# A change to a kernel

A Trainium2 kernel in raw Bass. Each change is traced through the code before it is run; then its result is given, and at the end why.

## The inputs

From the reference program:

~~~python
D_MODEL = 1024
BATCH = 1
SEQ = 256
DEPTH = 2
GRID_W = 64
A_HEADS = 4
A_DH = 64
B_HEADS = 8
B_DH = 64
NA_MAX_ROWS = 8
NA_COLS = 16
T5_BUCKETS = 32
T5_MAX_DIST = 128
Q_BLOCK = 128
C_HEADS = 4
C_DK = 128
C_DV = 256
C_GATE_RANK = 16
C_GATE_NORM = 16.0
C_CHUNK = 64
N_GROUPS = 4
EXP_PER_GROUP = 8
N_EXPERTS = N_GROUPS * EXP_PER_GROUP
TOP_K_IN_GROUP = 2
D_EXPERT = 512
EPS = 1e-6
MIX_WIDTH = A_HEADS * 2 * A_DH + B_HEADS * B_DH
EV_IN = 3 * A_HEADS * 2 * A_DH + 3 * B_HEADS * B_DH
OD_SIZES = (C_HEADS * C_DK, C_HEADS * C_DK, C_HEADS * C_DV, C_HEADS * C_DV, C_GATE_RANK, C_GATE_RANK)
OD_IN = sum(OD_SIZES)
N_EVEN = (DEPTH + 1) // 2
N_ODD = DEPTH // 2
kernel_name = "hybrid_diffattn_natten_gla_hmoe"
_drawn_inputs = setup_inputs
def setup_inputs(seed: int = 0) -> dict:
    key = jax.random.key(seed)
    ks = jax.random.split(key, 26)
    nrm = lambda k, shape, scale: jax.random.normal(k, shape, jnp.float32) * scale
    gain = lambda k, shape: 1.0 + nrm(k, shape, 0.02)
    return {
        'x': nrm(ks[0], (BATCH, SEQ, D_MODEL), 1.0),
        't5_bias': nrm(ks[1], (T5_BUCKETS, A_HEADS), 0.5),
        'norm_mix': gain(ks[2], (DEPTH, D_MODEL)),
        'norm_ffn': gain(ks[3], (DEPTH, D_MODEL)),
        'norm_final': gain(ks[4], (D_MODEL,)),
        'ev_w_in': nrm(ks[5], (N_EVEN, D_MODEL, EV_IN), D_MODEL ** -0.5),
        'ev_lambda': nrm(ks[6], (N_EVEN, 4, A_DH), 0.1),
        'ev_subln': gain(ks[7], (N_EVEN, 2 * A_DH)),
        'ev_rpb': nrm(ks[8], (N_EVEN, B_HEADS, 2 * NA_MAX_ROWS - 1, 2 * NA_COLS - 1), 0.5),
        'ev_w_out': nrm(ks[9], (N_EVEN, MIX_WIDTH, D_MODEL), MIX_WIDTH ** -0.5),
        'od_w_in': nrm(ks[10], (N_ODD, D_MODEL, OD_IN), D_MODEL ** -0.5),
        'od_w_gk_fwd': nrm(ks[11], (N_ODD, C_GATE_RANK, C_HEADS * C_DK), C_GATE_RANK ** -0.5),
        'od_b_gk_fwd': nrm(ks[12], (N_ODD, C_HEADS * C_DK), 0.1),
        'od_w_gk_bwd': nrm(ks[13], (N_ODD, C_GATE_RANK, C_HEADS * C_DK), C_GATE_RANK ** -0.5),
        'od_b_gk_bwd': nrm(ks[14], (N_ODD, C_HEADS * C_DK), 0.1),
        'od_out_norm': gain(ks[15], (N_ODD, C_DV)),
        'od_w_out': nrm(ks[16], (N_ODD, C_HEADS * C_DV, D_MODEL), (C_HEADS * C_DV) ** -0.5),
        'moe_w_grp': nrm(ks[17], (DEPTH, D_MODEL, N_GROUPS), D_MODEL ** -0.5),
        'moe_b_grp': nrm(ks[18], (DEPTH, N_GROUPS), 0.01),
        'moe_w_exp': nrm(ks[19], (DEPTH, D_MODEL, N_EXPERTS), D_MODEL ** -0.5),
        'moe_b_exp': nrm(ks[20], (DEPTH, N_EXPERTS), 0.01),
        'moe_w_gate': nrm(ks[21], (DEPTH, N_EXPERTS, D_MODEL, D_EXPERT), D_MODEL ** -0.5),
        'moe_w_up': nrm(ks[22], (DEPTH, N_EXPERTS, D_MODEL, D_EXPERT), D_MODEL ** -0.5),
        'moe_w_down': nrm(ks[23], (DEPTH, N_EXPERTS, D_EXPERT, D_MODEL), D_EXPERT ** -0.5),
    }
def setup_inputs(seed=0):
    import zlib
    import numpy as np
    out = dict(_drawn_inputs(seed))
    spreads = {}
    factors = {'norm_final': 2.869, 'od_b_gk_fwd': 2.71, 'od_out_norm': 3.193, 'moe_b_exp': 3.342}
    for name, (base, spread) in spreads.items():
        noise = np.random.default_rng([zlib.crc32(name.encode()), seed]).standard_normal(out[name].shape)
        drawn = base * np.exp(spread * noise) if base else spread * noise
        out[name] = __import__('jax').numpy.asarray(drawn.astype(out[name].dtype))
    for name, factor in factors.items():
        out[name] = (out[name] * factor).astype(out[name].dtype)
    return out
~~~

## The kernel

This version passes the check below. Parts that the changes do not touch are left out, as marked.

~~~python
from contextlib import ExitStack
import math
import concourse.bass as bass
import numpy as np
from concourse import mybir
OUTS = ["out"]
P = 128
F32 = mybir.dt.float32
I32 = mybir.dt.int32
ALU = mybir.AluOpType
ACT = mybir.ActivationFunctionType
AX_X = mybir.AxisListType.X
SEQ, D = 256, 1024
TILES = SEQ // P
KT = D // P
EPS = 1e-6
HALF = 512
# ... lines 18 to 21 left out
ROWS = SEQ // GRID_W
# ... lines 23 to 25 left out
C_HEADS, C_DK, C_DV, C_RANK, C_CHUNK = 4, 128, 256, 16, 64
# ... lines 27 to 49 left out
UNIT = 8 * HALF
IN_UNITS = 6
LOW = 2 * UNIT
ARENA = 4 * UNIT + LOW
SCRATCH = 1024
PARAMS = 5 * KT + 75
C_IDENT, C_TRIF, C_TRIB, C_RANKU, C_ONES, C_IOTA, C_CMASK, C_FALL, C_END = np.cumsum(
    [0, 128, 128, 128, 128, 1, 64, 256, 4]).tolist()
COL_UNITS = ((0, 1, 3, 4), (0, 1))
EDGE, MIDDLE = 24, 8
EDGE_Q = EDGE * ROWS
BLOCK_W = 16
# ... lines 62 to 81 left out
def query_order():
    parts = []
# ... lines 84 to 89 left out
    half, exact = T5_BUCKETS // 2, T5_BUCKETS // 4
# ... lines 91 to 95 left out
    at = P - 1 + np.arange(3 * P)[None, :] - np.arange(P)[:, None]
    return np.ascontiguousarray(np.asarray(t5_bias)[bucket[at]].transpose(0, 2, 1))
def window_bias(rpb):
    keys = column_order().reshape(4, 4 * BLOCK_W)
# ... lines 100 to 103 left out
        for rows, blocks in ((slice(0, EDGE_Q), (2 * t, 2 * t + 1)), (slice(EDGE_Q, P), (2, 1))):
# ... lines 105 to 112 left out
def parameters(a):
# ... lines 114 to 117 left out
    parts = [blocks(mix[0]), blocks(ffn[0]), blocks(mix[1]), blocks(ffn[1]),
             np.broadcast_to(bias, (P, 72)), np.asarray(a["od_out_norm"]).reshape(2, P).T, np.asarray(a["ev_subln"]).reshape(1, P).T,
             blocks(a["norm_final"])]
    return np.ascontiguousarray(np.concatenate(parts, axis=1))
# ... lines 122 to 125 left out
        units.append(u.transpose((1, 2, 0, 3) if c in columns else (1, 0, 2, 3)).reshape(P, UNIT))
# ... lines 127 to 131 left out
    for m, at in enumerate((0, 32)):
# ... lines 133 to 142 left out
def build(nc, A, out):
    ctx = ExitStack()
    with ctx:
        def sb(name, shape, dt=F32):
            return ctx.enter_context(nc.sbuf_tensor("sb_" + name, shape, dt))
        def sem(name):
            return ctx.enter_context(nc.semaphore(name))
        ctx.enter_context(nc.allow_non_contiguous_dma(reason="small strided constants"))
        x = sb("x", [P, TILES, D])
        hn = sb("hn", [P, TILES, D])
# ... lines 153 to 156 left out
        weights = sb("weights", [P, IN_UNITS * UNIT + ARENA])
# ... lines 158 to 160 left out
        psum = ctx.enter_context(nc.psum_tensor("psum", [P, 8, HALF], F32))
        unit = [weights[:, u * UNIT:(u + 1) * UNIT] for u in range(IN_UNITS + 3)]
        SLOT = {"gate": 0, "up": 3, "down": 6}
        arena = weights[:, IN_UNITS * UNIT:]
        held = arena[:, 3 * UNIT:4 * UNIT]
        held_down = arena[:, 4 * UNIT:5 * UNIT]
        used = [0]
# ... lines 168 to 173 left out
        before = cst[:, C_RANKU:C_RANKU + 128]
# ... lines 175 to 187 left out
        rrms = tiny(10)
# ... lines 189 to 200 left out
        used[0] = 0
        qkT = carve(16 * SEQ).rearrange("p (b t) -> p b t", b=16)
        V0 = carve(TILES * D).rearrange("p (t n) -> p t n", t=TILES)
# ... lines 204 to 206 left out
        at = used[0]
        block_scratch = [arena[:, at:at + 2 * D]]
        row_sums = [arena[:, at + 2 * D:at + 4 * D]]
        parts = [arena[:, at + 4 * D:at + 4 * D + 3 * SEQ]]
# ... lines 211 to 224 left out
        used[0] = 5 * UNIT
# ... lines 226 to 228 left out
        used[0] = 0
# ... lines 230 to 233 left out
        V1 = carve(TILES * D).rearrange("p (t n) -> p t n", t=TILES)
        sg1 = carve(TILES * D).rearrange("p (t n) -> p t n", t=TILES)
        GATE_ROW = 32
        gT = carve(SEQ)
        ep = carve(C_HEADS * 2 * SEQ).rearrange("p (h m t) -> p h m t", h=C_HEADS, m=2)
        lgtmp = ep.rearrange("p h m t -> p (h m t)").rearrange("p (c n) -> p c n", c=4)
        en = carve(C_HEADS * 2 * SEQ).rearrange("p (h m t) -> p h m t", h=C_HEADS, m=2)
        assert used[0] >= 3 * UNIT
        wgk = carve(HALF)
# ... lines 243 to 252 stand in the diff
        o1 = hn
        lastg = tiny(2 * C_HEADS * 4).rearrange("p (m h c) -> p m h c", m=2, h=C_HEADS)
        used[0] = 5 * UNIT
        hsel = hT
        sel = carve(TILES * GROUP_SLOTS).rearrange("p (t s) -> p t s", t=TILES)
        hid = carve(HALF)
        up_rows = arena[:, used[0]:used[0] + UNIT // 2]
# ... lines 260 to 265 stand in the diff
        rt_oh = carve(TILES * 4).rearrange("p (t c) -> p t c", t=TILES)
        rt_top = carve(TILES * 8).rearrange("p (t c) -> p t c", t=TILES)
# ... lines 268 to 285 left out
        in_full = [sem(f"in_full{c}") for c in range(IN_UNITS)]
# ... lines 287 to 313 left out
        inv_done = sem("inv_done")
# ... lines 315 to 321 left out
        proj_psum = sem("proj_psum")
        block_sums, product_psum = sem("block_sums"), sem("product_psum")
        part_read, block_done = sem("part_read"), sem("block_done")
        proj0_done = sem("proj0_done")
# ... lines 326 to 332 left out
        proj1_done, sg_done = sem("proj1_done"), sem("sg_done")
# ... lines 334 to 375 left out
        GATHER_BANKS = (7, 5, 6, 7)
        PAIR_GATHER_BANKS = (7, 5, 6, 4)
# ... lines 378 to 386 left out
            return 4 * n + n // 2
        def x_blocks(t, r):
# ... lines 389 to 408 stand in the diff
            at = (2 * (h % 2) + t) * P
            return psum[:, 6 + h // 2, at:at + P]
# ... lines 411 to 427 left out
        block = ctx.enter_context(nc.Block())
        @block.sync
        def _(sp):
            rows_free = ((mixT_done, 2), (mixT_done, 6))
            arena_free = ((o_psum, 8 + B_PAIRS), (mixT_done, 2 + 4))
            def mixer_weights(layer):
                for c in range(IN_UNITS):
                    if layer == 1:
                        sp.wait_ge(main.used[KINDS[c // 3]], ROUNDS)
# ... lines 437 to 549 left out
            for layer in range(2):
# ... lines 551 to 557 left out
                with sp.If(extra > 0):
                    for kind in KINDS:
                        sp.wait_ge(main.used[kind], layer * ROUNDS + HEAVY_ROUND + 1)
# ... lines 561 to 564 left out
                    for kind in KINDS:
                        sp.wait_ge(more.used[kind], (past + extra) * ROUNDS + 1)
# ... lines 567 to 578 left out
        def _(gp):
            gp.memset(warm, 1.0).then_inc(gp_done, 1)
            gp.memset(dif[:, 0, 0:P], 0.0).then_inc(gp_done, 1)
            def made(ins, count):
                ins.then_inc(block_sums, 1)
                gp.wait_ge(block_sums, count)
            def sum_rows(layer, before):
                gp.wait_ge(hT_done, stages(2 * layer) + 4)
                s1, s2, s3, s4 = (row_sum(layer, i) for i in range(4))
                made(gp.tensor_tensor(s1, token_block(1, 0), token_block(1, 1), ALU.add), before + 1)
                made(gp.tensor_tensor(s2, s1, token_block(0, 0), ALU.subtract), before + 2)
                made(gp.tensor_tensor(s3, token_block(0, 0), token_block(1, 0), ALU.subtract), before + 3)
                made(gp.tensor_tensor(s4, token_block(0, 1), s2, ALU.subtract), before + 4)
# ... lines 592 to 608 stand in the diff
                gp.tensor_tensor(wr[:, l], wr[:, l], gain[:, 2 * l + 1].unsqueeze(2).to_broadcast([P, KT, 36]),
                                 ALU.mult).then_inc(wr_scaled, 1)
            gp.wait_ge(wr_scaled, 2)
            for t in range(TILES):
                rows = slice(64 * (1 - t), 64 * (2 - t))
                gp.wait_ge(proj0_done, 9 + t)
                if t:
                    gp.wait_ge(mid_done, t)
                gp.tensor_copy(Vmid[rows], V0[rows, t, HALF:D]).then_inc(mid_done, 1)
# ... lines 618 to 625 stand in the diff
        def _(act):
            act.dma_start(lead[:, 0:PARAMS + P], A["lead"]).then_inc(lead_loaded, 16)
            act.wait_ge(gp_done, 1)
# ... lines 629 to 657 left out
            def square_roots(n, t):
                i = TILES * n + t
                act.wait_ge(ms_done, i + 1)
                if n % 2 and t:
                    act.wait_ge(sumsq_done, stages(n) + 5)
                    nc.scalar.activation(rms[:, i:i + 1], sumsq_last[:, n // 2:n // 2 + 1], ACT.Sqrt,
                                         bias=ms_part[:, i:i + 1], scale=1.0 / D).then_inc(rms_done, 1)
                    return
                nc.scalar.activation(rms[:, i:i + 1], rms[:, i:i + 1], ACT.Sqrt).then_inc(rms_done, 1)
            def take_part(w, i):
                layer = BY_BLOCKS[w][0]
                act.wait_ge(product_psum, 6 * w + (1, 3, 4)[i])
# ... lines 670 to 679 stand in the diff
                for j in range(KT):
                    nc.scalar.activation(hTc[:, j].rearrange("p (c r w) -> p c r w", r=ROWS, w=BLOCK_W),
                                         hT[:, j].rearrange("p (r c w) -> p c r w", r=ROWS, w=BLOCK_W),
                                         ACT.Copy).then_inc(hTc_done, 1)
                for i in range(3):
                    take_part(0, i)
# ... lines 686 to 706 left out
                def turned(u):
# ... lines 708 to 710 left out
                    nc.scalar.activation(prT[:, u % 2], psum[:, 4 + u % 2, 0:SEQ], ACT.Copy).then_inc(prT_done, 1)
# ... lines 712 to 739 left out
            def mixer1():
# ... lines 741 to 743 left out
                for c in range(4):
                    act.wait_ge(labs_done, c + 1)
                    nc.scalar.activation(lgtmp[:, c], lgtmp[:, c], ACT.Exp, scale=-1.0).then_inc(lexp_done, 1)
# ... lines 747 to 749 left out
                for h in range(C_HEADS):
# ... lines 751 to 753 left out
                    nc.scalar.activation(en[:, h], b, ACT.Exp, scale=-1.0).then_inc(exp_done, 1)
                    if h >= C_HEADS - 2:
                        take_part(1, h - (C_HEADS - 2))
                take_part(1, 2)
                for i in range(3):
                    take_part(2, i)
                def keys(h):
                    act.wait_ge(prT_psum, 12 + h + 1)
                    nc.scalar.activation(ktok[:, h % 2].rearrange("p t m n -> p (t m n)"), psum[:, 3],
                                         ACT.Copy).then_inc(prT_done, 1)
                def squares(h):
                    act.wait_ge(o1_psum, h + 1)
                    for t in range(TILES):
                        nc.scalar.activation(o1[:, t, h * C_DV:(h + 1) * C_DV],
                                             psum[:, 6 + h % 2, t * C_DV:(t + 1) * C_DV], ACT.Square,
                                             accum_out=oss1[:, 4 * t + h:4 * t + h + 1]).then_inc(oss_done, 1)
                def roots(i):
# ... lines 771 to 787 stand in the diff
                squares(C_HEADS - 1)
                roots(2)
            def gates_turned(s, group, rows):
                act.wait_ge(s.gselT_psum, group + 1)
                n_t = HALF if rows == ROUND_SLOTS else SEQ
                nc.scalar.activation(gselT.rearrange("p h t -> p (h t)")[0:rows, 0:n_t], psum[0:rows, 7, 0:n_t],
                                     ACT.Copy).then_inc(s.gselT_done, 1)
            def expert_round(s, n, group=None, rows=ROUND_SLOTS, first=False):
                act.wait_ge(s.used["gate"], n + (1 + s.started))
                nc.scalar.activation(hid[0:rows], psum[0:rows, 0], ACT.Silu).then_inc(s.silu_done, 1)
# ... lines 798 to 800 left out
                nc.scalar.activation(hidT[:, 0:FT * rows], psum[:, 4, 0:FT * rows], ACT.Copy).then_inc(s.hidT_done, 1)
                act.wait_ge(s.y0_psum, n + 1)
                nc.scalar.activation(ysel[0:rows, 0:HALF], psum[0:rows, 2], ACT.Copy).then_inc(s.y0_done, 1)
# ... lines 804 to 840 left out
        def _(dve):
# ... lines 842 to 848 left out
            def mean_square(n, t):
# ... lines 850 to 852 left out
                part, last = ms_part[:, i:i + 1], sumsq[:, first + 1:first + 2]
# ... lines 854 to 856 left out
                dst = part if n % 2 and t else rms[:, i:i + 1]
                nc.vector.scalar_tensor_tensor(out=dst, in0=last, scalar=1.0 / D, in1=part, op0=ALU.mult, op1=ALU.add
                                               ).then_inc(ms_done, 1)
            def inverse_root(n, t):
# ... lines 861 to 863 left out
                if n in (0, 2):
                    ins.then_inc(inv_done, 1)
                    dve.wait_ge(inv_done, n + t + 1)
# ... lines 867 to 889 left out
                    inverse(n, t)
            def take_block(w, i):
# ... lines 892 to 905 stand in the diff
                    nc.vector.tensor_scalar(dst, bank, by, None, ALU.mult).then_inc(block_done, 1)
            def take_inv_row(layer):
                dve.wait_ge(inv_psum, layer + 1)
                chained(nc.vector.tensor_copy(inv_row[layer], psum[:, 6, 0:SEQ]))
            def mixer0():
                def projected(i):
                    dve.wait_ge(proj_psum, i + 1)
                    c, half = i // 2, i % 2
                    bank = psum[:, i % 2]
                    if c == 5:
                        nc.vector.tensor_scalar(V0[:, half, HALF:D], bank, rrmsB[:, half:half + 1], None, ALU.mult
                                                ).then_inc(proj0_done, 1)
                    elif c == 4:
                        raw = bank.rearrange("p (k r i h w) -> p k h r i w", k=2, r=ROWS, i=2, h=2)
                        inv = inv_row[0].rearrange("p (r i h w) -> p h r i w", r=ROWS, i=2, h=2)
                        for k in range(2):
                            dst = qkT[:, 12 + 2 * half + k, :].rearrange("p (h i r w) -> p h r i w", h=2, i=2, r=ROWS)
                            for h in range(2):
                                ins = nc.vector.tensor_tensor(dst[:, h], raw[:, k, h], inv[:, h], ALU.mult)
                        ins.then_inc(proj0_done, 1)
                    elif c == 3:
                        raw = bank.rearrange("p (b r w) -> p b r w", b=2, r=ROWS)
                        inv = inv_row_q.rearrange("p (r w) -> p r w", r=ROWS)
                        for at, cols in QUERY_PARTS:
                            n = ROWS * (cols.stop - cols.start)
                            dst = qkT[:, 8 + 2 * half:10 + 2 * half, at:at + n].rearrange("p b (r w) -> p b r w", r=ROWS)
                            by = inv[:, :, cols].unsqueeze(1).to_broadcast([P, 2, ROWS, cols.stop - cols.start])
                            ins = nc.vector.tensor_tensor(dst, raw[:, :, :, cols], by, ALU.mult)
                        ins.then_inc(proj0_done, 1)
# ... lines 935 to 998 left out
                def placed_B(v):
                    dve.wait_ge(o_psum, 8 + v + 1)
                    o = psum[:, PAIR_BANKS[v], 0:SEQ].rearrange("p (t q) -> p t q", t=TILES)
                    dst = mixT[:, 4 + v].rearrange("p (r w) -> p r w", r=ROWS)
# ... lines 1003 to 1031 left out
                scale = oms[:, 8:16].rearrange("p (t h) -> p h t", t=TILES)
# ... lines 1033 to 1081 left out
            def mixer1():
# ... lines 1083 to 1091 left out
                def projected(i):
                    dve.wait_ge(proj_psum, 2 * IN_UNITS + i + 1)
                    bank = psum[:, i % 2]
                    dst = (qT, kT)[i // 2][:, 2 * (i % 2):2 * (i % 2) + 2, :]
# ... lines 1096 to 1112 left out
                for m, last in ((0, C_CHUNK - 1), (1, 0)):
                    src = ep[:, :, m, :].rearrange("p h (c i) -> p h c i", i=C_CHUNK)[:, :, :, last]
                    dst = lastg[:, m]
# ... lines 1116 to 1130 left out
                def masked(h):
                    dve.wait_ge(sc_psum, 12 + h + 1)
                    mask = cmask.unsqueeze(1).to_broadcast([P, 2, 2, P])
                    a4 = att.rearrange("p (t m i) -> p t m i", t=2, m=2)
                    nc.vector.tensor_tensor(a4, psum[:, 2].rearrange("p (t m i) -> p t m i", t=2, m=2),
                                            mask, ALU.min).then_inc(sc_read, 1)
                    dve.wait_ge(sc_read, 12 + h + 1)
                    for t in range(TILES):
                        chained(nc.vector.scalar_tensor_tensor(out=a4[:, t], in0=cmask, scalar=-1.0, in1=a4[:, t],
                                                               op0=ALU.mult, op1=ALU.max))
                    nc.vector.tensor_tensor(attm[:, h % 3].rearrange("p (t i) -> p t i", t=2), a4[:, :, 0],
                                            a4[:, :, 1], ALU.add).then_inc(att_done, 1)
                def states(h, step):
                    dve.wait_ge(u_psum, 3 * h + step + 1)
                    for m in range(2):
                        c = step if m == 0 else 3 - step
                        u = psum[:, 4 + m, 0:C_DV]
                        e = lastg[:, m, h, c:c + 1]
                        dst = state[:, h % 2, m, step]
                        if step == 0:
                            nc.vector.tensor_scalar(dst, u, e, None, ALU.mult).then_inc(u_read, 1)
                        else:
                            nc.vector.tensor_tensor(dst, u, state[:, h % 2, m, step - 1], ALU.add
                                                    ).then_inc(u_read, 1)
                    dve.wait_ge(u_read, 6 * h + 2 * step + 2)
                    if step:
                        for m in range(2):
                            c = step if m == 0 else 3 - step
                            dst = state[:, h % 2, m, step]
                            nc.vector.tensor_scalar(dst, dst, lastg[:, m, h, c:c + 1], None, ALU.mult
                                                    ).then_inc(state_done, 1)
                        dve.wait_ge(state_done, 4 * h + 2 * step)
# ... lines 1163 to 1169 stand in the diff
                def mean_squares(i):
                    dve.wait_ge(oss_done, 8 + 2 * OUT_HEADS[i].stop)
                    nc.vector.tensor_scalar(head_values(orr1, i), head_values(oss1, i), 1.0 / C_DV, EPS,
                                            ALU.mult, ALU.add).then_inc(oms_done, 1)
                def divided(i):
# ... lines 1175 to 1178 left out
                    o4 = o1.rearrange("p t (h n) -> p t h n", h=C_HEADS)[:, :, hs]
                    nc.vector.tensor_tensor(o4, o4, head_values(oss1, i).unsqueeze(3).to_broadcast(
                        [P, TILES, hs.stop - hs.start, C_DV]), ALU.mult).then_inc(o1_done, 1)
                def turned(r):
                    dve.wait_ge(mixT_psum, 2 + r + 1)
                    nc.vector.tensor_tensor(mixT[:, 2 * r:2 * r + 2, :],
                                            psum[:, r].rearrange("p (v t) -> p v t", v=2),
# ... lines 1186 to 1199 stand in the diff
                mean_squares(1)
                divided(1)
                for r in range(C_HEADS - 1):
                    turned(r)
                gated(C_HEADS - 1)
# ... lines 1205 to 1505 left out
        def _(pe):
            def mm(o, l, r, start, stop):
                return nc.tensor.matmul(o, l, r, start=start, stop=stop, skip_group_check=True)
# ... lines 1509 to 1561 left out
            def plain_tokens(j, i):
# ... lines 1563 to 1567 left out
            def project(layer, c, i, group, step, by_token, free=None):
                if c == layer == i == 0:
                    pe.wait_ge(first_full[step], 16)
                elif i == step == 0 or (c == layer == step == 0):
                    pe.wait_ge(in_full[c], 16 * (layer + 1))
                if step == 0 and free:
                    pe.wait_ge(*free)
                if by_token:
                    w = unit[c].rearrange("p (j n) -> p j n", j=KT)
                    for j in range(4 * step, 4 * step + 4):
                        ins = mm(psum[:, group % 2], by_token(j, i), w[:, j, :], j == 0, j == KT - 1)
                else:
                    w = unit[c].rearrange("p (b j n) -> p b j n", b=4, j=KT)
                    for j in range(KT):
                        if layer == c == i == step == 0 and j == 4:
                            pe.wait_ge(hT_done, 4)
                        ins = mm(psum[:, group % 2, step * SEQ:(step + 1) * SEQ], w[:, 2 * i + step, j], hT[:, j, :],
# ... lines 1585 to 1621 stand in the diff
                for i, (t, half) in enumerate(OUT_ORDER):
                    if i == 2:
# ... lines 1624 to 1647 left out
            def mixer0():
                def project0(g, step):
                    c = g // 2
                    free = None
                    if 2 <= g < 4:
                        free = (proj0_done, g - 1)
                    elif g == 6:
                        free = (block_done, 3)
                    elif g > 6:
                        free = (proj0_done, g - 3)
# ... lines 1658 to 1695 left out
                def values(u):
# ... lines 1697 to 1753 left out
            def mixer1():
                def project1(g, step):
# ... lines 1756 to 1768 stand in the diff
                    mm(psum[:, 2 + c], gT[rows, t * P:(t + 1) * P], wgk[rows, :], True, True).then_inc(lx_psum, 1)
                def scores(h):
# ... lines 1771 to 1785 left out
                def chunk_kv(h, step):
                    if step == 0:
                        pe.wait_ge(prT_done, 12 + h + 1)
                    if h or step:
                        pe.wait_ge(u_read, 6 * h + 2 * step)
# ... lines 1791 to 1827 left out
                for h in range(C_HEADS):
                    for m in range(2):
                        for t in range(TILES):
                            ins = mm(psum[:, 4 + h, m * SEQ + t * P:m * SEQ + (t + 1) * P],
                                     lg[:, 2 * t + m, h * P:(h + 1) * P], tri[m], True, True)
                    ins.then_inc(cum_psum, 1)
# ... lines 1834 to 1868 stand in the diff
                        b, t = 2 * r + i // 2, i % 2
                        ins = nc.tensor.transpose(psum[:, r, i * P:(i + 1) * P], o1[:, t, b * P:(b + 1) * P], ident)
                    ins.then_inc(mixT_psum, 1)
                for r in range(C_HEADS - 1):
                    turn_o1(r)
                project_out(1, range(8), {2 * r: (mixT_done, 2 + r + 1) for r in range(C_HEADS)},
                            6, lambda: turn_o1(C_HEADS - 1))
            def route(layer):
# ... lines 1877 to 1880 left out
                mm(psum[:, 0, 32:64], ones, rt_M[:, 0], True, False).then_inc(rank_psum, 1)
# ... lines 1882 to 1891 left out
                mm(psum[:, 0, 32:64], before, rt_M[:, 1], False, True).then_inc(rank_psum, 1)
                mm(psum[:, 2, 64:96], ones, rt_M[:, 1], False, True).then_inc(rank_psum, 1)
# ... lines 1894 to 1913 left out
            def gather_pair(s, gn, after, b, k):
                if b == 0:
                    pe.wait_ge(s.early_sel, 2 * k + 2 if s is main else k + 1)
                bank = PAIR_GATHER_BANKS[b]
# ... lines 1918 to 1927 left out
            def gather_round(s, gn, after, h):
                pe.wait_ge(s.sel_done, gn * 2 + 1)
                for b in range(2):
                    bank = GATHER_BANKS[2 * h + b]
# ... lines 1932 to 2173 left out
~~~

## The check

Each version is built for the chip and then run in the instruction-level simulator with its race detector on. The run must end, and the outputs must be finite and agree with the reference within bounds. A version can fail by a data race, a semaphore race, a deadlock, NaN or inf, wrong values, a read of memory that it has not written, or a refusal by the build. The simulator fills memory that was never written with NaN and refuses most reads of bytes that still belong to an earlier tile.

## Change 1, to the kernel above

~~~diff
--- before.py
+++ after.py
@@ -243,10 +243,11 @@
         wgf = carve(KT * (GATE_ROW + C_RANK)).rearrange("p (j c) -> p j c", j=KT)
         assert used[0] <= 4 * UNIT
         inv_row.append(carve(SEQ))
+        second_sums = arena[:, used[0]:used[0] + 2 * D]
         att = carve(HALF)
         attm = carve(3 * SEQ).rearrange("p (b n) -> p b n", b=3)
         ktok = carve(2 * HALF).rearrange("p (b t m n) -> p b t m n", b=2, t=2, m=2)
-        block_scratch.append(arena[:, used[0]:used[0] + 2 * D])
+        block_scratch += [arena[:, used[0]:used[0] + 2 * D], second_sums]
         parts.append(arena[:, used[0] + 2 * D:used[0] + 2 * D + 3 * SEQ])
         state = carve(2 * 2 * 3 * C_DV).rearrange("p (b m c n) -> p b m c n", b=2, m=2, c=3)
         row_sums.append(carve(4 * HALF))
@@ -260,6 +261,7 @@
         gselT = carve(2 * SEQ).rearrange("p (h t) -> p h t", h=2)
         ysel = carve(D)
         hidT = carve(HALF)
+        parts.append(arena[:, used[0]:used[0] + 3 * SEQ])
         rt_logit = carve(TILES * 36).rearrange("p (t c) -> p t c", t=TILES)
         rt_a = carve(TILES * 32).rearrange("p (t c) -> p t c", t=TILES)
         rt_b = carve(TILES * 32).rearrange("p (t c) -> p t c", t=TILES)
@@ -389,20 +391,31 @@
             if (t, r) == (1, 0):
                 return hid.rearrange("p (j t) -> p j t", j=4)
             return hT[:, 4 * r:4 * r + 4, t * P:(t + 1) * P]
-        BY_BLOCKS = ((0, 2), (1, 2), (1, 3))
-        BLOCK_BANKS = ((2, 0), (0, 1), (1, 0))
+        BY_BLOCKS = ((0, 2), (1, 2), (1, 3), (1, 4), (1, 5))
+        GATES = 3
+        BLOCK_BANKS = ((2, 0), (0, 1), (1, 0), (0, 1), (1, 0))
+        SUM_MADE = (dict(t2=6, t3=7, t4=8), dict(t2=14, t3=15, t4=23), dict(t2=17, t3=18, t4=24),
+                    dict(t3=19, t2=20, t1=25, t4=26), dict(t3=21, t2=22, t1=27, t4=28))
+        def blocks_before(w):
+            return 4 * min(w, GATES) + 3 * max(w - GATES, 0)
         def token_block(t, kh):
             return hT[:, 4 * kh:4 * kh + 4, t * P:(t + 1) * P]
         def weight_block(c, kh, n):
             return unit[c].rearrange("p (j n) -> p j n", j=KT)[:, 4 * kh:4 * kh + 4, n * SEQ:(n + 1) * SEQ]
         def row_sum(layer, i):
             return row_sums[layer][:, i * HALF:(i + 1) * HALF].rearrange("p (j t) -> p j t", j=4)
-        def weight_sum(layer, i):
-            return block_scratch[layer][:, i * D:(i + 1) * D].rearrange("p (j n) -> p j n", j=4)
-        def part(layer, i):
-            return parts[layer][:, i * SEQ:(i + 1) * SEQ]
-        def sums_made(w, i):
-            return 4 * (BY_BLOCKS[w][0] + 1) + 4 * w + i
+        def weight_sum(w, i):
+            if w < GATES:
+                return block_scratch[w][:, i * D:(i + 1) * D].rearrange("p (j n) -> p j n", j=4)
+            return (sg1[:, 1, :], hn[:, :, SEQ:3 * SEQ])[w - GATES]
+        def sum_column(w, j):
+            if w < GATES:
+                return weight_sum(w, 1)[:, j]
+            if w == GATES:
+                return sg1[:, 1, j * SEQ:(j + 1) * SEQ]
+            return hn[:, j // 2, (1 + j % 2) * SEQ:(2 + j % 2) * SEQ]
+        def part(w, i):
+            return parts[(0, 1, 1, 2, 2)[w]][:, i * SEQ:(i + 1) * SEQ]
         PROJ_UNITS = 12
         PAIR_BANKS = (2, 3, 0, 1)
         def head_A(h, t):
@@ -592,17 +605,38 @@
             def sum_weights(w):
                 layer, c = BY_BLOCKS[w]
                 b11, b12, b21, b22 = (weight_block(c, kh, n) for kh in range(2) for n in range(2))
-                t1, t2 = (weight_sum(layer, i) for i in range(2))
+                t1, t2 = (weight_sum(w, i) for i in range(2))
                 gp.wait_ge(in_full[c], 16 * (layer + 1))
-                if w == 2:
-                    gp.wait_ge(product_psum, 6 * (w - 1) + 4)
-                made(gp.tensor_tensor(t1, b12, b11, ALU.subtract), sums_made(w, 1))
-                made(gp.tensor_tensor(t2, b22, t1, ALU.subtract), sums_made(w, 2))
-                made(gp.tensor_tensor(b12, b22, b12, ALU.subtract), sums_made(w, 3))
+                made(gp.tensor_tensor(t1, b12, b11, ALU.subtract), SUM_MADE[w]["t2"] - 1)
+                made(gp.tensor_tensor(t2, b22, t1, ALU.subtract), SUM_MADE[w]["t2"])
+                made(gp.tensor_tensor(b12, b22, b12, ALU.subtract), SUM_MADE[w]["t3"])
+            def sum_last(w):
+                c = BY_BLOCKS[w][1]
+                b21, t2 = weight_block(c, 1, 0), weight_sum(w, 1)
                 gp.wait_ge(product_psum, 6 * w + 2)
-                made(gp.tensor_tensor(b21, b21, t2, ALU.subtract), sums_made(w, 4))
+                made(gp.tensor_tensor(b21, b21, t2, ALU.subtract), SUM_MADE[w]["t4"])
+            def gate_blocks(w, kh, n):
+                block = weight_block(BY_BLOCKS[w][1], kh, n)
+                return block if w == GATES else block.rearrange("p (a b) n -> p a b n", a=2)
+            def gate_sum(w):
+                t2 = weight_sum(w, 1)
+                return t2.rearrange("p (j n) -> p j n", j=4) if w == GATES else t2.rearrange("p a (b n) -> p a b n", b=2)
+            def sum_gates(w):
+                b11, b12, b22 = gate_blocks(w, 0, 0), gate_blocks(w, 0, 1), gate_blocks(w, 1, 1)
+                gp.wait_ge(in_full[BY_BLOCKS[w][1]], 16 * 2)
+                if w > GATES:
+                    gp.wait_ge(inv_done, 4)
+                made(gp.tensor_tensor(b12, b22, b12, ALU.subtract), SUM_MADE[w]["t3"])
+                made(gp.tensor_tensor(gate_sum(w), b12, b11, ALU.add), SUM_MADE[w]["t2"])
+            def sum_gates_last(w):
+                b11, b21, b22 = gate_blocks(w, 0, 0), gate_blocks(w, 1, 0), gate_blocks(w, 1, 1)
+                gp.wait_ge(product_psum, 6 * w + 1)
+                made(gp.tensor_tensor(b11, b22, gate_sum(w), ALU.subtract), SUM_MADE[w]["t1"])
+                gp.wait_ge(product_psum, 6 * w + 2)
+                made(gp.tensor_tensor(b21, b21, gate_sum(w), ALU.subtract), SUM_MADE[w]["t4"])
             sum_rows(0, 0)
             sum_weights(0)
+            sum_last(0)
             gp.wait_ge(lead_loaded, 16)
             gp.wait_ge(cst_loaded, 2 * 16)
             for l in range(2):
@@ -618,8 +652,14 @@
             for layer in range(2):
                 if layer:
                     sum_rows(1, 8)
-                    sum_weights(1)
-                    sum_weights(2)
+                    for w in (1, 2):
+                        sum_weights(w)
+                    for w in (3, 4):
+                        sum_gates(w)
+                    for w in (1, 2):
+                        sum_last(w)
+                    for w in (3, 4):
+                        sum_gates_last(w)
                 gp.wait_ge(up_quarter_used, 3 * layer + 2)
                 gp.memset(moe_sum[:, :, :], 0.0).then_inc(sum_cleared, 1)
         @block.scalar
@@ -670,10 +710,10 @@
                 if i == 0:
                     act.wait_ge(inv_done, 2 * layer + 2)
                     if w:
-                        act.wait_ge(block_done, 4 * w)
+                        act.wait_ge(block_done, blocks_before(w))
                 n = TILES * 2 * layer + (0, 0, 1)[i]
                 bank = BLOCK_BANKS[w][(0, 0, 1)[i]]
-                nc.scalar.activation(part(layer, i), psum[:, bank, 0:SEQ], ACT.Copy, scale=rrms[:, n:n + 1]
+                nc.scalar.activation(part(w, i), psum[:, bank, 0:SEQ], ACT.Copy, scale=rrms[:, n:n + 1]
                                      ).then_inc(part_read, 1)
             def mixer0():
                 act.wait_ge(hT_done, 4)
@@ -771,17 +811,37 @@
                     act.wait_ge(oms_done, 1 + i + 1)
                     r = head_values(orr1, i)
                     nc.scalar.activation(r, r, ACT.Sqrt).then_inc(orms_done, 1)
+                def gate_row(w):
+                    act.wait_ge(block_done, blocks_before(w) + 3)
+                    g = sg1[:, 0, (w - GATES) * HALF:(w - GATES + 1) * HALF]
+                    nc.scalar.activation(g, g, ACT.Silu).then_inc(sg_done, 1)
+                def gate_block(w):
+                    act.wait_ge(block_done, blocks_before(w) + 2)
+                    g = sg1[:, 1, (w - GATES) * HALF + SEQ:(w - GATES + 1) * HALF]
+                    nc.scalar.activation(g, g, ACT.Silu).then_inc(sg_done, 1)
+                def gate_last(w):
+                    act.wait_ge(proj_psum, 2 * IN_UNITS + 2 * BY_BLOCKS[w][1] + 2)
+                    i = 2 * TILES + 1
+                    at = (w - GATES) * HALF
+                    nc.scalar.activation(sg1[:, 1, at:at + SEQ], psum[:, BLOCK_BANKS[w][0], 0:SEQ], ACT.Silu,
+                                         scale=rrms[:, i:i + 1]).then_inc(sg_done, 1)
                 keys(0)
-                for h in range(C_HEADS):
-                    half, t = h // 2, h % 2
-                    act.wait_ge(proj_psum, 2 * IN_UNITS + 9 + h)
-                    i = 2 * TILES + t
-                    nc.scalar.activation(sg1[:, t, half * HALF:(half + 1) * HALF], psum[:, h % 2],
-                                         ACT.Silu, scale=rrms[:, i:i + 1]).then_inc(sg_done, 1)
-                    if h + 1 < C_HEADS:
-                        keys(h + 1)
-                    if 1 <= h < C_HEADS - 1:
-                        squares(h - 1)
+                for i in range(3):
+                    take_part(3, i)
+                keys(1)
+                gate_block(3)
+                gate_row(3)
+                gate_last(3)
+                keys(2)
+                take_part(4, 0)
+                squares(0)
+                take_part(4, 1)
+                take_part(4, 2)
+                keys(3)
+                squares(1)
+                gate_block(4)
+                gate_row(4)
+                gate_last(4)
                 roots(0)
                 squares(C_HEADS - 2)
                 roots(1)
@@ -892,14 +952,14 @@
                 layer, c = BY_BLOCKS[w]
                 t, n = ((0, 0), (1, 1), (0, 1), (1, 0))[i]
                 bank = psum[:, BLOCK_BANKS[w][(1, 0, 1, 0)[i]], 0:SEQ]
-                values = V1 if layer else V0
-                at = ((c - 2) * 2 + n) * SEQ
+                values = sg1 if w >= GATES else V1 if layer else V0
+                at = ((c - (4 if w >= GATES else 2)) * 2 + n) * SEQ
                 dst = values[:, t, at:at + SEQ]
                 by = rrms[:, TILES * 2 * layer + t:TILES * 2 * layer + t + 1]
                 if i < 3:
                     dve.wait_ge(product_psum, 6 * w + (2, 5, 6)[i])
                     dve.wait_ge(part_read, 3 * w + (1, 3, 2)[i])
-                    nc.vector.scalar_tensor_tensor(out=dst, in0=bank, scalar=by, in1=part(layer, (0, 2, 1)[i]),
+                    nc.vector.scalar_tensor_tensor(out=dst, in0=bank, scalar=by, in1=part(w, (0, 2, 1)[i]),
                                                    op0=ALU.mult, op1=ALU.add).then_inc(block_done, 1)
                 else:
                     dve.wait_ge(proj_psum, 2 * IN_UNITS * layer + 2 * c + 2)
@@ -1163,7 +1223,7 @@
                 def gated(h):
                     dve.wait_ge(oss_done, 8 + 2 * h + 2)
                     if h % 2 == 0:
-                        dve.wait_ge(sg_done, 2 * (h // 2) + 2)
+                        dve.wait_ge(sg_done, 3 * (h // 2) + 3)
                     cols = slice(h * C_DV, (h + 1) * C_DV)
                     nc.vector.tensor_tensor(o1[:, :, cols], psum[:, 6 + h % 2].rearrange("p (t n) -> p t n", t=2),
                                             sg1[:, :, cols], ALU.mult).then_inc(o1_read, 1)
@@ -1186,14 +1246,29 @@
                                             outn.unsqueeze(2).to_broadcast([P, 2, SEQ]), ALU.mult
                                             ).then_inc(mixT_done, 1)
                 masked(0)
-                for h in range(C_HEADS):
-                    states(h, 0)
-                    states(h, 1)
-                    if h + 1 < C_HEADS:
-                        masked(h + 1)
-                    states(h, 2)
-                    if 1 <= h < C_HEADS - 1:
-                        gated(h - 1)
+                take_block(3, 0)
+                states(0, 0)
+                states(0, 1)
+                masked(1)
+                take_block(3, 1)
+                take_block(3, 2)
+                states(0, 2)
+                states(1, 0)
+                states(1, 1)
+                masked(2)
+                take_block(4, 0)
+                states(1, 2)
+                gated(0)
+                states(2, 0)
+                states(2, 1)
+                masked(3)
+                states(2, 2)
+                take_block(4, 1)
+                gated(1)
+                states(3, 0)
+                take_block(4, 2)
+                states(3, 1)
+                states(3, 2)
                 mean_squares(0)
                 divided(0)
                 gated(C_HEADS - 2)
@@ -1585,37 +1660,55 @@
                                  j == 0, j == KT - 1)
                 if step == 1:
                     ins.then_inc(proj_psum, 1)
-            def project_by_blocks(w):
+            def block_product(w, i):
                 layer, c = BY_BLOCKS[w]
                 first, second = BLOCK_BANKS[w]
+                made, before = SUM_MADE[w], blocks_before(w)
                 def product(bank, rows, weights, start):
                     for j in range(4):
-                        ins = mm(psum[:, bank, 0:SEQ], rows[:, j], weights[:, j], start and j == 0, j == 3)
+                        ins = mm(psum[:, bank, 0:SEQ], rows[:, j], weights(j), start and j == 0, j == 3)
                     return ins
-                pe.wait_ge(in_full[c], 16 * (layer + 1))
-                if w == 1:
-                    pe.wait_ge(proj1_done, 3)
-                elif w == 2:
-                    pe.wait_ge(block_done, 4 * w - 1)
-                product(first, token_block(0, 0), weight_block(c, 0, 0), True).then_inc(product_psum, 1)
-                if w == 2:
-                    pe.wait_ge(block_done, 4 * w)
+                def block(kh, n):
+                    return lambda j: weight_block(c, kh, n)[:, j]
+                if i == 0:
+                    pe.wait_ge(in_full[c], 16 * (layer + 1))
+                    if w == 1:
+                        pe.wait_ge(proj1_done, 3)
+                    elif w:
+                        pe.wait_ge(block_done, before - (1 if w <= GATES else 0))
+                    product(first, token_block(0, 0), block(0, 0), True).then_inc(product_psum, 1)
+                elif i == 1:
+                    if w < 2:
+                        pe.wait_ge(*((proj0_done, 3), (proj1_done, 4))[layer])
+                    elif w <= GATES:
+                        pe.wait_ge(block_done, before)
+                    else:
+                        pe.wait_ge(sg_done, 3)
+                    product(second, token_block(0, 1), block(1, 0), True).then_inc(product_psum, 1)
+                elif i == 2:
+                    pe.wait_ge(part_read, 3 * w + 1)
+                    pe.wait_ge(block_sums, made["t2"])
+                    product(first, row_sum(layer, 1), lambda j: sum_column(w, j), False).then_inc(product_psum, 1)
+                elif i == 3:
+                    pe.wait_ge(block_done, before + 1)
+                    if w >= GATES:
+                        pe.wait_ge(block_sums, made["t1"])
+                    weights = block(0, 0) if w >= GATES else lambda j: weight_sum(w, 0)[:, j]
+                    product(second, row_sum(layer, 0), weights, True).then_inc(product_psum, 1)
+                elif i == 4:
+                    pe.wait_ge(part_read, 3 * w + 2)
+                    pe.wait_ge(block_sums, made["t3"])
+                    product(first, row_sum(layer, 2), block(0, 1), False).then_inc(product_psum, 1)
+                elif i == 5:
+                    pe.wait_ge(part_read, 3 * w + 3)
+                    product(second, row_sum(layer, 3), block(1, 1), False).then_inc(product_psum, 1)
                 else:
-                    pe.wait_ge(*((proj0_done, 3), (proj1_done, 4))[layer])
-                product(second, token_block(0, 1), weight_block(c, 1, 0), True).then_inc(product_psum, 1)
-                pe.wait_ge(part_read, 3 * w + 1)
-                pe.wait_ge(block_sums, sums_made(w, 2))
-                product(first, row_sum(layer, 1), weight_sum(layer, 1), False).then_inc(product_psum, 1)
-                pe.wait_ge(block_done, 4 * w + 1)
-                product(second, row_sum(layer, 0), weight_sum(layer, 0), True).then_inc(product_psum, 1)
-                pe.wait_ge(part_read, 3 * w + 2)
-                pe.wait_ge(block_sums, sums_made(w, 3))
-                product(first, row_sum(layer, 2), weight_block(c, 0, 1), False).then_inc(product_psum, 1)
-                pe.wait_ge(part_read, 3 * w + 3)
-                product(second, row_sum(layer, 3), weight_block(c, 1, 1), False).then_inc(product_psum, 1)
-                pe.wait_ge(block_done, 4 * w + 2)
-                pe.wait_ge(block_sums, sums_made(w, 4))
-                product(first, token_block(1, 1), weight_block(c, 1, 0), False).then_inc(proj_psum, 2)
+                    pe.wait_ge(block_done, before + 2)
+                    pe.wait_ge(block_sums, made["t4"])
+                    product(first, token_block(1, 1), block(1, 0), False).then_inc(proj_psum, 2)
+            def project_by_blocks(w):
+                for i in range(7):
+                    block_product(w, i)
             def project_out(layer, blocks, turned, hook_at, hook):
                 pe.wait_ge(out_full, 32 * (layer + 1))
                 w = [unit[c].rearrange("p (b n) -> p b n", b=KT) for c in OUT_UNITS]
@@ -1756,13 +1849,9 @@
                     c = g // 2
                     if g < 2:
                         free = None
-                    elif g < 4:
+                    else:
                         free = (proj1_done, g - 1)
-                    elif g < 10:
-                        free = (block_done, g + 3)
-                    else:
-                        free = (sg_done, g - 9)
-                    project(1, c, g % 2, g, step, None if c in COL_UNITS[1] else plain_tokens, free)
+                    project(1, c, g % 2, g, step, None, free)
                 def gates(c):
                     t, m = c // 2, c % 2
                     rows = slice(m * GATE_ROW, m * GATE_ROW + C_RANK + 1)
@@ -1834,35 +1923,40 @@
                 for w in (1, 2):
                     project_by_blocks(w)
                 scores(0)
-                project1(8, 0)
-                pe.wait_ge(block_done, 12)
+                block_product(3, 0)
+                block_product(3, 1)
                 chunk_kv(0, 0)
-                project1(8, 1)
+                block_product(3, 2)
+                block_product(3, 3)
                 chunk_kv(0, 1)
                 scores(1)
-                project1(9, 0)
+                block_product(3, 4)
+                block_product(3, 5)
                 chunk_kv(0, 2)
-                project1(9, 1)
+                block_product(3, 6)
                 chunk_kv(1, 0)
                 scores(2)
                 chunk_kv(1, 1)
-                project1(10, 0)
+                block_product(4, 0)
+                block_product(4, 1)
                 chunk_kv(1, 2)
                 outputs(0)
                 chunk_kv(2, 0)
-                project1(10, 1)
+                block_product(4, 2)
+                block_product(4, 3)
                 chunk_kv(2, 1)
                 scores(3)
-                project1(11, 0)
+                block_product(4, 4)
                 chunk_kv(2, 2)
                 outputs(1)
                 chunk_kv(3, 0)
-                project1(11, 1)
+                block_product(4, 5)
                 chunk_kv(3, 1)
+                block_product(4, 6)
                 chunk_kv(3, 2)
                 outputs(2)
                 outputs(3)
-                pe.wait_ge(sg_done, C_HEADS)
+                pe.wait_ge(sg_done, 2 * 3)
                 def turn_o1(r):
                     pe.wait_ge(o1_done, max(r, 1))
                     for i in range(4):
~~~

### Trace

1. Hunks in order.
 - Carving: `second_sums` is an alias of 2D words from `att` on. `block_scratch` gains a third entry, `second_sums`, and `parts` a third, at `rt_logit`.
 - Tables: `BY_BLOCKS` gains w=3 (unit 4) and w=4 (unit 5). `BLOCK_BANKS`, `SUM_MADE`, `blocks_before`, `weight_sum` and `sum_column` follow. The t2 of w=3 lies in `sg1[:, 1, :]`, that of w=4 in `hn[:, :, 256:768]`.
 - GpSimd: `sum_last`, `sum_gates`, `sum_gates_last` and a new order; semaphore `block_sums`.
 - ScalarE: `take_part` by w; `gate_row`, `gate_block`, `gate_last` and a new interleaving; `sg_done` now reaches 6.
 - VectorE: `take_block` writes `sg1` for w>=3; `gated` waits on 3 or 6; new interleaving.
 - TensorE: `block_product(w, i)`, `project1` cut down, interleaving changed, final wait 6.

2. `block_sums` counts. Layer 0 gives 1-4 from rows, 5, 6, 7 from `sum_weights(0)`, and 8 from `sum_last(0)`. Layer 1 gives 9-12 from rows, 13-15 for w=1, 16-18 for w=2, 19 and 20 for w=3, 21 and 22 for w=4, 23 and 24 from `sum_last`, 25 and 26 for w=3, 27 and 28 for w=4. `SUM_MADE` has exactly these. Only GpSimd raises it, and each op is followed by `gp.wait_ge(block_sums, count)`, so it rises one at a time.

3. Algebra of the gate sums. The old form has t1 = b12-b11, t2 = b22-t1, t3 = b22-b12, t4 = b21-t2. The new one has t3 = b22-b12 in place, t2 = t3+b11, t1 = b22-t2 = b12-b11, t4 = b21-t2. They are equal. t1 overwrites b11 after `product_psum` 6w+1, whose product read b11. t4 overwrites b21 after 6w+2. Both are sound for the weights. For w=4, `sum_column` picks `hn[:, j//2, (1 + j%2)*256 ...]`, which agrees with `p a (b n) -> p a b n`.

4. Scratch of w=2. `second_sums` spans 2048 words over `att` (512), `attm` (768) and the first 768 of `ktok`. Could `masked(0)` or `keys(0)` overwrite it early? Both depend on `scores(0)`, which follows `project_by_blocks(2)`, whose last product waits for `block_sums` 24. GpSimd's last read of that t2 is op 24. Closed. `block_scratch[1]` with its parts takes 2048+768 = 2816 of the 3072 words of `state`; the first `states` comes later still.

5. PSUM banks. w=2 has (1, 0), w=3 has (0, 1), w=4 has (1, 0). For w=3, i=0 writes bank 0 after `block_done` 11, which is `take_block(2, 2)` reading bank 0. i=1 writes bank 1 after 12. For w=4, i=0 writes bank 1 after 15, the read by `take_block(3, 2)`. i=1 writes bank 0 after `sg_done` 3, the read by `gate_last(3)`. No bank conflict is left here.

6. Can the interleavings lock? `block_product(3, 3)` needs `block_done` 13 from `take_block(3, 0)`, which needs `product_psum` 20 and `part_read` 10; ScalarE gives that right after `keys(0)`. `block_product(3, 6)` needs 14, placed after `masked(1)`, whose `scores(1)` is already issued. `take_block(4, 0)` needs `product_psum` 26 and `part_read` 13; ScalarE reaches it through `gate_last(3)` and `keys(2)`, both fed earlier in TensorE's order. `take_block(4, 1)` needs 29 and `part_read` 15, both fed before `outputs(1)`. No cycle appears in the printed waits.

7. Lifetime of t2 of w=3 in `sg1[:, 1, :]`. The readers are TensorE at i=2, and GpSimd at op 25, `gate_sum(w)` in t1, and op 26, `made(gp.tensor_tensor(b21, b21, gate_sum(w), ALU.subtract), SUM_MADE[w]["t4"])`. The output blocks land in `sg1` too. `take_block(3, 0)` has (t, n) = (0, 0), so it writes `sg1[:, 0, 0:256]`, clear of t2. `take_block(3, 1)` has (1, 1), at = ((4-4)*2+1)*256 = 256, and writes `sg1[:, 1, 256:512]`, column block j=1 of t2. Is op 26 finished by then?

8. Waits before that write are `product_psum` 6*3+5 = 23 and `part_read` 9+3 = 12. Count 23 is i=4 of w=3. On TensorE up to there the `block_sums` waits are 20 at i=2, 25 at i=3 and 19 at i=4. So 25 is the highest value that stands behind 23. `part_read` 12 is `take_part(3, 2)`, which waits for `product_psum` 22; again at most 25. The wait for 26 is only in i=6, and i=6 itself waits for `block_done` 14, which is `take_block(3, 1)` itself. It is therefore behind the write, not ahead of it.

9. Could something else on VectorE's queue bring 26? Before it stand `take_block(3, 0)`, `states(0, 0)`, `states(0, 1)` and `masked(1)`, which wait for `u_psum` and `sc_psum`, raised by `chunk_kv(0, 1)` and `scores(1)`, issued before `block_product(3, 4)`. Parts of those two bodies are left out, but the changed code gives them no new wait, and the only printed waits for t4 are in i=6. GpSimd starts op 26 after its own 25 and needs only `product_psum` 20. Its read of all 1024 words of `sg1[:, 1, :]` and VectorE's write of 256 of them are unordered. The Trainium skill's overview says unsynchronised engines run in parallel and meet only through semaphores, so being earlier in practice is no order.

10. The same for w=4. t2 is `hn[:, :, 256:768]`, and `o1 = hn`. `squares(1)` on ScalarE writes `o1[:, t, 256:512]` for both t. It stands after `take_part(4, 2)` (`product_psum` 28, behind which is `block_sums` 27) and waits for `o1_psum` 2 from `outputs(1)`, issued after `block_product(4, 4)`, which waits for 21. GpSimd's op 28 reads the same `hn` words, and TensorE's wait for 28 is in `block_product(4, 6)`, after `outputs(1)`. This pair is unordered too, as is `gated(1)` on VectorE, which also writes those columns of `o1`.

11. Remaining places. `gate_block`, `gate_row` and `gate_last` all run on ScalarE, so `sg_done` 3 and 6 stand for whole heads. `gated(0)` waits for 3 and `gated(2)` for 6. `gate_block` and `gate_last` write further columns of `sg1[:, 1]`: `gate_last(3)` writes 0:256 after `proj_psum`, which is behind 26, hence ordered. w=4 outputs go to `sg1` columns 512:1024; `take_block(4, 1)` is behind `block_sums` 27, past op 26.

12. Weighing. Arithmetic, counts, banks and progress hold. The faults are two write-after-read pairs: `take_block(3, 1)` against GpSimd's op 26 in `sg1`, met first, and `squares(1)` against op 28 in `hn`. No semaphore orders either on any schedule, so the race detector should report the first. Wrong values would need the overlap to occur in time, which is less certain. The forecast is a data race.

Verdict before the run: it fails with a data race (chance of passing: 8 in 100).

### Result

The version failed with a data race.

~~~text
RaceCondition: Single-core race (core 0)
WRITE(sb_weights) without proper synchronization with prior op READ(sb_weights) which is Pool instruction #38, but this WRITE is only synchronized with Pool instructions through #37.
Prior Instruction I-2592 :  PL TensorTensor wait:S[product_psum]>=20 out=[dt.float32@sb_weights_set+18432:[[49152, 128], [512, 4], [1, 256]]] in=[dt.float32@sb_weights_set+18432:[[49152, 128], [512, 4], [1, 256]], dt.float32@sb_weights_set+31744:[[49152, 128], [1, 1024]]] op=AluOpType.subtract  update:S[block_sums]++1
Current Instruction I-4583 : DVE TensorScalarPtr wait:S[part_read]>=12 out=[dt.float32@sb_weights_set+32000:[[49152, 128], [1, 256]]] in=[dt.float32@psum_set:[[4096, 128], [1, 256]], dt.float32@sb_small_set+47:[[149, 128], [1, 1]], dt.float32@sb_weights_set+48512:[[49152, 128], [1, 256]]] op0=AluOpType.mult reverse0=False op1=AluOpType.add reverse1=False apply_transpose=False is_tensor_scalar_addr=False is_scalar_tensor_tensor=True is_tensor_tensor_scan=False negate_second_output=False  update:S[block_done]++1
~~~

## Trying a fix

Steps 7 to 9 found it: I-2592 is op 26, whose input at 31744 is the t2 of w=3; I-4583 is `take_block(3, 1)`, writing 32000 behind Pool #37 only. VectorE needs `block_sums` 26. Step 10's pair likewise needs 28 before `squares(1)`.

~~~diff
--- before.py
+++ after.py
@@ -839,4 +839,5 @@
                 take_part(4, 2)
                 keys(3)
+                act.wait_ge(block_sums, SUM_MADE[4]["t4"])
                 squares(1)
                 gate_block(4)
@@ -960,4 +961,6 @@
                     dve.wait_ge(product_psum, 6 * w + (2, 5, 6)[i])
                     dve.wait_ge(part_read, 3 * w + (1, 3, 2)[i])
+                    if (w, i) == (GATES, 1):
+                        dve.wait_ge(block_sums, SUM_MADE[w]["t4"])
                     nc.vector.scalar_tensor_tensor(out=dst, in0=bank, scalar=by, in1=part(w, (0, 2, 1)[i]),
                                                    op0=ALU.mult, op1=ALU.add).then_inc(block_done, 1)
~~~

Both writers now wait for GpSimd's last read, and `gated(1)` follows `squares(1)` through `oss_done` 12. Op 26 needs only `product_psum` 20 and op 28 only 26, both from products issued before the new waits matter, so no cycle arises. No count or space changes. The remaining risk is another overlap, likely in the left-out users of the aliased arena, that the first race hid. Chance of passing: 82 in 100.

The patched version passed the check.

The run confirms that the two waits together pass; neither was tested alone, and the patched version was not run on a chip. The patch cures both overlaps and keeps the change. It gives up overlap of `take_block(3, 1)` with operation 26 and of `squares(1)` with operation 28. By the printed waits the first wait could also stand in `block_product(3, 4)`; that was not run. "Op 26 needs only `product_psum` 20" is false: earlier waits on GpSimd's queue include `in_full[5]` and `inv_done` 4, and they stand ahead of op 28 too. The code that loads unit 5 is partly left out, so it is the passing run that shows no deadlock through them.

## Why change 1 failed

A temporary's words may be overwritten only after its last reader has finished, whichever engine reads; a count raised by the reader's previous operation does not cover it. The rule is the race detector's, and the skill's overview agrees. Before the change `sg1` and `hn` held no GpSimd temporary here. On a chip a late GpSimd could subtract gate outputs from `b21`, making the last product wrong; how often was not run.

The trace in hindsight. Steps 7 to 9 decided it. Step 11 is false where it says "`gate_block` and `gate_last` write further columns". `gate_block(3)` writes `sg1[:, 1, 256:512]`, the same columns as `take_block(3, 1)`, and waits for `block_done` 14, so it too was unordered with operation 26. The added VectorE wait orders it as well. Step 12's "two write-after-read pairs" is therefore too few: it leaves out `gate_block(3)` against operation 26, and `gated(1)` against operation 28, which step 10 names.

Step 10's second pair was in the failing version by the printed waits, though the message does not reach it. In the patched version the ScalarE wait orders it.

Step 9 rested partly on left-out bodies of `chunk_kv` and `scores`; the message settles that doubt for the pair it names.

To carry over. To carry over, when a temporary is parked in words that will later be overwritten, list its last reader on every engine and check that each writer of those words waits, directly or through another engine, for that reader's own count or, behind a compute reader, for that of a later compute instruction of its engine, and not only for the one before it, unless an explicit drain orders the two.
